# A change to a kernel

A Trainium2 kernel in raw Bass. Each change is traced through the code before it is run; then its result is given, and at the end why.

## The inputs

From the reference program:

~~~python
D_MODEL = 1024
BATCH = 1
SEQ = 512
DEPTH = 1
N_META = 16
BLOCK = 128
WINDOW = 128
HEAD_DIM = 64
A_HEADS = D_MODEL // 256
A_V_DIM = 2 * HEAD_DIM
A_WIDTH = A_HEADS * A_V_DIM
B_HEADS = D_MODEL // 128
B_KV_HEADS = max(1, B_HEADS // 4)
B_GROUP = B_HEADS // B_KV_HEADS
B_WIDTH = B_HEADS * HEAD_DIM
D_FF = -(-8 * D_MODEL // (3 * 256)) * 256
EPS = 1e-6
QA_W = A_HEADS * 2 * HEAD_DIM
KA_W = A_HEADS * 2 * HEAD_DIM
VA_W = A_WIDTH
QB_W = B_WIDTH
KB_W = B_KV_HEADS * HEAD_DIM
VB_W = B_KV_HEADS * HEAD_DIM
GATE_W = D_MODEL
PROJ_W = QA_W + KA_W + VA_W + QB_W + KB_W + VB_W + 2 * GATE_W
DEPTH_2 = 2
N_A_LAYERS = (DEPTH_2 + 1) // 2
N_C_LAYERS = DEPTH_2 // 2
D_FF_2 = 4 * D_MODEL
NEG = -1e30
CONV_WIDTH = D_MODEL // 2
CONV_GROUPS = 8
CONV_K = 3
MLA_HEADS = 8
MLA_NOPE = 64
MLA_ROPE = 32
MLA_V = 64
MLA_KV_RANK = 256
MLA_Q_RANK = 3 * MLA_KV_RANK
ROPE_THETA = 10000.0
MLA_Q_BLOCK = 128
A_IN = 3 * CONV_WIDTH + MLA_Q_RANK + MLA_KV_RANK + MLA_ROPE
NSA_HEADS = 16
def setup_inputs(seed=0):
    out = dict(first_inputs(seed))
    for name, value in second_inputs(seed + 1).items():
        if name != "x":
            out[name + "_2"] = value
    return out
def setup_inputs(seed=0):
    import zlib
    import numpy as np
    out = dict(_drawn_inputs(seed))
    spreads = {}
    factors = {'subln_gain': 3.862,
     'sink_logits': 8.0,
     'a_q_norm_2': 8.0,
     'a_kv_norm_2': 4.289,
     'c_cmp_pe_k_2': 8.0}
    for name, (base, spread) in spreads.items():
        noise = np.random.default_rng([zlib.crc32(name.encode()), seed]).standard_normal(out[name].shape)
        drawn = base * np.exp(spread * noise) if base else spread * noise
        out[name] = __import__('jax').numpy.asarray(drawn.astype(out[name].dtype))
    for name, factor in factors.items():
        out[name] = (out[name] * factor).astype(out[name].dtype)
    return out
~~~

## The kernel

This version passes the check below. Parts that the changes do not touch are left out, as marked.

~~~python
from collections import defaultdict
from contextlib import ExitStack
import numpy as np
import concourse.bass as bass
from concourse import mybir
from concourse.alu_op_type import AluOpType as ALU
ACT = mybir.ActivationFunctionType
AX = mybir.AxisListType
F32 = mybir.dt.float32
F16 = mybir.dt.float16
BF16 = mybir.dt.bfloat16
P = 128
T = 512
NQ = T // P
M = 16
TM = T + M
D = 1024
KD = D // P
HD = 64
# ... lines 20 to 23 left out
EPS = 1e-6
WS = 64.0
NEG = -1e30
NCMP = 31
NCP = 32
# ... lines 29 to 36 left out
LEAD = 4
LEADS = ("qa", "ffgu", "cv", "up0", "kvc", "up1")
SIX = ("ffgu", "cv", "up0", "up1")
# ... lines 40 to 42 left out
        self.name, self.kind, self.n, self.k, self.width, self.o0, self.tau0 = name, kind, n, k, width, o0, tau0
    def tile(self, j, k):
        if self.name in LEADS and j < LEAD:
            return self.tau0 + k * LEAD + j
        return self.tau0 + (j * self.k + k if self.kind == "T" else k * self.width)
class Plan:
    def __init__(self):
        self.st, self.order = {}, []
        self.o = self.tau = self.ms = 0
        self.out_ms, self.unit_ms, self.out_tau, self.marks = [], {}, [], set()
        for name, kind, n, k, width in STAGES:
# ... lines 54 to 66 left out
            else:
                for t in range(n):
                    for kk in range(k):
                        tau = self.tau + kk * width
                        last = kk == k - 1
# ... lines 72 to 83 left out
        self.bank, self.before = [], []
        turn, last = 0, {}
# ... lines 86 to 124 left out
STAGES = (
# ... lines 126 to 129 left out
    + [("wo", "T", KD, KD, 1), ("ffgu", "T", 2 * KFF1, KD, 1), ("ffd", "T", KD, KFF1, 1),
# ... lines 131 to 136 left out
       ("cwo", "T", KD, KD, 1), ("up1", "T", KFF2, KD, 1), ("dn1", "T", KD, KFF2, 1)]
)
RHS = [("x0", 8), ("qa", 4), ("qb", 4), ("ka", 4), ("kb", 1), ("ya", 4), ("yb", 4), ("mrg", 8), ("x1", 8), ("ff", KFF1), ("xb", 8), ("conv", 4),
       ("ckv", 2), ("cq", 6), ("kr", 1), ("kn", 4), ("qr", 2), ("qn", 4), ("ymla", 4), ("p1", 8), ("h0", KFF2), ("p2", 8), ("z", 4), ("pe", 1),
       ("ks", 2), ("kw", 2), ("hid", 2), ("q2", 8), ("ynsa", 8), ("p3", 8), ("h1", KFF2)]
SRC = [("mrg", 8), ("ff", KFF1), ("xb", 8), ("conv", 4), ("p1", 8), ("h0", KFF2), ("p2", 8), ("hid", 2),
       ("p3", 8), ("h1", KFF2), ("out", 8)]
# ... lines 144 to 150 stand in the diff
BAND = (((0, 0, 0, 2 * P), (3, 2 * P, 2 * P, 2 * P)), ((1, 0, 0, 3 * P),), ((2, 0, P, 3 * P),))
class Kind:
    def __init__(self, name, tiles, branches, pre, nat, keys, extra, rhs):
        self.name, self.tiles, self.branches, self.pre = name, tiles, branches, pre
        self.nat, self.keys, self.extra, self.rhs = nat, keys, extra, rhs
# ... lines 156 to 164 left out
        self.last = half == 1 and b == kind.branches - 1
# ... lines 166 to 221 left out
        return t if t is not None and t.kind.name in ("diff", "win") else None
# ... lines 223 to 240 left out
        last = {}
# ... lines 242 to 250 left out
        for _, _, c in r.pre:
# ... lines 252 to 323 left out
    for _ in range(3):
# ... lines 325 to 365 left out
CONSTANTS, KEEP_TO = const_columns()
# ... lines 367 to 378 left out
def build_program(nc, x_in, stream, consts, params, aux, out):
    ctx = ExitStack()
    with ctx:
        def sb(name, shape, dt=F32):
            return ctx.enter_context(nc.sbuf_tensor(name, shape, dt))
        def sem(name):
            return ctx.enter_context(nc.semaphore(name))
# ... lines 386 to 388 left out
        X = sb("X", [P, KD, TM])
        xx = sb("xx", [P, KD, 2, TM], F16)
        xx32 = xx[:, :, :, :].rearrange("p a b c -> p (a b c)").bitcast(F32).rearrange("p (a b) -> p a b", a=KD)
        xa = [xx[:, :, 0, :], xx[:, :, 1, :]]
        sq = sb("sq", [P, 2, TM])
        acc = sb("acc", [P, TM])
        rs = sb("rs", [P, TM])
        rn = sb("rn", [P, NQ + 1])
        rt = sb("rt", [P, 2, NQ + 1])
        diag = sb("diag", [P, TM])
        rsq = sb("rsq", [P, T])
        rnk = sb("rnk", [P, NQ])
        tmp = sb("tmp", [P, 4, T])
        src = sb("src", [P, 2, T])
        ident = sb("ident", [P, P])
# ... lines 404 to 409 left out
        ones = sb("ones", [P, P])
# ... lines 411 to 429 left out
        ARENA = 20800
# ... lines 431 to 464 left out
        ya4, _ = view(qd0, [4, 2, T], F16)
        yb4, _ = view(qw0, [4, 2, T], F16)
        ya_, yb_ = ([a[:, :, x, :] for x in range(2)] for a in (ya4, yb4))
        mg, at = pair(0, [KD, T])
        ffh, at = pair(0, [KFF2, T])
        stage_c, _ = view(ARENA - KEEP_TO, [KEEP_TO])
        cos, at = view(0, [T])
        sin, at = view(at, [T])
        mx, at = pair(at, [KD, T])
# ... lines 474 to 478 left out
        vpad, _ = view(at, [2 + T])
# ... lines 480 to 495 left out
        cbias_t, _ = view(at, [4, T])
# ... lines 497 to 502 left out
        m_att, _ = view(6080, [8, T])
# ... lines 504 to 550 left out
        pT = ctx.enter_context(nc.psum_tensor("pT", [P, 2, 512], F32))
        pO = ctx.enter_context(nc.psum_tensor("pO", [P, 2, 512], F32))
# ... lines 553 to 561 left out
        mm_done = sem("mm_done")
        evicted = sem("evicted")
        computed = sem("computed")
        rhs_hi = sem("rhs_hi")
        rhs_ready = sem("rhs_ready")
        squared = sem("squared")
        sq_summed = sem("sq_summed")
        norm_mm = sem("norm_mm")
        mean_ready = sem("mean_ready")
        rstd_ready = sem("rstd_ready")
        diag_ready = sem("diag_ready")
        norm_wide = sem("norm_wide")
        rs_ready = sem("rs_ready")
        dve_chain = sem("dve_chain")
# ... lines 576 to 614 left out
        S = PL.st
        def pcol(name, k=0, n=1):
            a = PARAM[name][0]
            return par[:, a + k:a + k + n]
        def out_bank(o):
            b = PL.bank[o]
            return pS[:, b, :] if b < 4 else (pT, pO)[b - 4][:, 0, :]
        def pe_bank(c):
            return (pO, pT)[c][:, 1, 0:1]
        def rope_bank(n):
            return (pT, pO, pT)[n][:, 0, :]
        def nat_bank(c):
            return ring_bank(NAT_BANK[c])
        def ring_bank(b):
# ... lines 629 to 634 stand in the diff
        @block.gpsimd
        def _(pool):
            pool.wait_ge(basics_ready, 1)
            def norm_power(name, meta=False):
                pool.wait_ge(mean_ready, NORM[name] + 1)
                if meta:
                    pool.tensor_tensor(rt[0:M, 1, NQ:NQ + 1], rt[0:M, 0, NQ:NQ + 1], half_neg[0:M, 0:1], ALU.pow)
                pool.tensor_tensor(rt[:, 1, 0:NQ], rt[:, 0, 0:NQ], half_neg[:, 0:NQ], ALU.pow).then_inc(rstd_ready, 1)
# ... lines 643 to 664 left out
            pool.wait_ge(mm_done, PL.out_ms[S["ffd"].o0 + KD - 1])
            pool.wait_ge(rstd_ready, NORM["xb"] + 1)
# ... lines 667 to 681 left out
        def _(pe):
            unit = [-1]
            def weights(tau, n=1):
                u = tau // TPU
                if u != unit[0]:
                    pe.wait_ge(lo_split, u + 1)
                    unit[0] = u
                a = (tau % TPU) * P
                return w_hi[:, u % WR, a:a + n * P], w_lo[:, u % WR, a:a + n * P]
# ... lines 691 to 701 stand in the diff
                    wh, wl = weights(tau)
                    ah, al = rhs(0, k), rhs(1, k)
                    f, l = k == 0, k == s.k - 1
                    if meta is not None:
                        mps, mr = meta
                        pe.matmul(mps, wh, mr(0, k), start=f, stop=False)
                        pe.matmul(mps, wh, mr(1, k), start=False, stop=False)
                        pe.matmul(mps, wl, mr(0, k), start=False, stop=l)
                    pe.matmul(ps, wh, ah, start=f, stop=False)
                    pe.matmul(ps, wh, al, start=False, stop=False)
                    mm = pe.matmul(ps, wl, ah, start=False, stop=l)
                    if (tau, 0) in PL.marks:
                        mm.then_inc(mm_done, 1)
            def out_N(s, lhs, meta=None):
                w = s.width * P
                for t in range(NQ):
# ... lines 718 to 720 left out
                    for k in range(s.k):
                        tau = s.tile(0, k)
                        wh, wl = weights(tau, s.width)
# ... lines 724 to 730 left out
                        mm = pe.matmul(ps, lhs(1, k)[:, a], wh, start=False, stop=l)
                        if (tau, t) in PL.marks:
                            mm.then_inc(mm_done, 1)
            def of(a):
                return lambda q, k: a[q][:, k, 0:T]
            xr = of(xa)
# ... lines 737 to 759 stand in the diff
                    pe.matmul(pO[0:M, 1, 4:5], acc[:, T:TM], ones[:, 0:1], start=True, stop=True)
                for t in range(NQ):
# ... lines 762 to 774 stand in the diff
                    pe.wait_ge(nat_exped, last[1])
                elif last is not None:
                    pe.wait_ge(lse_rows, last[1])
            def extra_scores(kind, n, c):
                ring_free("nat", c)
                ps = nat_bank(c)
                for tile in range(2 * KINDS[kind].tiles):
                    for qi in (range(NQ) if kind != "nsa" else (n,)):
# ... lines 783 to 789 left out
                        mm = pe.matmul(ps[:, at:at + w], q2[:, qs], k2[:, k0:k0 + w], start=False, stop=True)
                mm.then_inc(nat_scored, 1)
            def nat_scores(t, i):
# ... lines 793 to 797 left out
                for qi, c0, k0, n in t.nat[i]:
# ... lines 799 to 802 left out
                    if t.kind.name == "win":
                        b0 = P - qi * P + k0
                        mm = pe.matmul(ps[:, c0:c0 + n], sident[:, 4 * t.half + t.j, :], near[:, b0:b0 + n], start=False, stop=True)
                    elif t.kind.name == "diff":
                        mm = pe.matmul(ps[:, d:d + P], sident[:, 2 * t.j + 1, :], near[:, P:2 * P], start=False, stop=True)
                    else:
                        mm = pe.matmul(ps[:, d:d + P], identb[:, :], causal[:, :], start=False, stop=True)
                mm.then_inc(nat_scored, 1)
            def key_scores(t, i):
# ... lines 812 to 817 left out
                if i == len(t.keys):
                    k0, w = (KC0, NCP) if t.kind.name == "nsa" else (KM0, KM0)
                    for half in range(2):
                        blk = 2 * (t.j % 2) + half if t.kind.name == "nsa" else half
                        at = k0 - w * blk
                        for x, (q, k) in enumerate(extra_passes(t.kind.name, 2 * t.j + half)):
                            mm = pe.matmul(ps, k[:, at:at + P], q, start=half == 0 and x == 0, stop=half == 1 and x == 1)
                    mm.then_inc(key_scored, 1)
                    return
                for kb, c0, q0, n in t.keys[i]:
# ... lines 828 to 831 left out
                    if t.kind.name == "win":
                        b0 = P - kb * P + q0
                        mm = pe.matmul(ps[:, c0:c0 + n], sident[:, 4 * t.half + t.j, :], near[:, b0:b0 + n], start=False, stop=True)
                    elif t.kind.name == "diff":
                        mm = pe.matmul(ps[:, d:d + P], sident[:, 2 * t.j + 1, :], near[:, P:2 * P], start=False, stop=True)
                    else:
                        mm = pe.matmul(ps[:, d:d + P], causal[:, :], identb[:, :], start=False, stop=True)
# ... lines 839 to 861 left out
            def turn_lse(t):
# ... lines 863 to 869 left out
                for qi in range(NQ):
                    mm = pe.transpose(t16[:, qi * P:(qi + 1) * P], lse_cols[:, qi, :], identh[:, :])
# ... lines 872 to 908 left out
            pe.wait_ge(rs_ready, 1)
# ... lines 910 to 913 left out
            pe.wait_ge(evicted, S["qb"].o0 + 2)
            out_N(S["vb"], full, meta=pO[0:M, 0, 0:P])
            pe.wait_ge(tables_ready, 1)
            pe.wait_ge(evicted, S["vb"].o0 + NQ)
# ... lines 918 to 921 left out
            for n in range(KD):
# ... lines 923 to 926 left out
                out_T(S[f"mrg_a{n}"], 0, of(ya_))
                out_T(S[f"mrg_b{n}"], 0, of(yb_))
            for j in range(KD):
                out_T(S["wo"], j, of(mg), rhs_wait=None if j else PL.r["mrg"])
            lead(S["ffgu"], "x1", "ffgu")
# ... lines 932 to 939 stand in the diff
            for j in range(2):
                out_T(S["ckv"], j, xr)
            out_T(S["kr"], 0, xr)
            norm_sum("ckv")
            out_T(S["cq"], 0, xr)
            norm_spread("ckv")
            def rope(n, o):
                pe.wait_ge(evicted, o + 1)
# ... lines 948 to 961 left out
            out_T(S["qr"], 0, of(cqs), rhs_wait=PL.r["cq"])
# ... lines 963 to 965 left out
            rope(2, S["qr"].o0 + 1)
            for j in range(4):
                out_T(S["qn"], j, of(cqs))
            pe.wait_ge(zeroed, ZERO_MLA)
            pe.wait_ge(rope_laid, 16 * 12)
            pe.wait_ge(evicted, S["qn"].o0 + 1)
# ... lines 972 to 986 stand in the diff
                out_T(S["kw"], j, xr)
            pe.wait_ge(rhs_ready, PL.r["ks"])
            for c, name in enumerate(("ck1", "cv1")):
                s = S[name]
                bank_free(s.o0)
                ps = out_bank(s.o0)[:, 0:2 * NCMP].rearrange("p (a n) -> p a n", a=2)
                bs = pe_bank(c)
                for k in range(CL):
                    tau = s.tile(0, k)
                    wh, wl = weights(tau)
# ... lines 997 to 1004 left out
                    mm = pe.matmul(ps, wl, rh, start=False, stop=l)
                    if (tau, 0) in PL.marks:
                        mm.then_inc(mm_done, 1)
# ... lines 1008 to 1010 left out
            out_T(S["ck2"], 0, lambda q, k: hid[q][:, 0, 0:2 * NCMP], n_cols=2 * NCMP, rhs_wait=PL.r["hid"])
# ... lines 1012 to 1014 left out
            wh, wl = weights(s.tau0)
            for a in range(2):
# ... lines 1017 to 1020 left out
                mm = pe.matmul(ps, hh, wl, start=False, stop=True)
            mm.then_inc(mm_done, 1)
            out_N(S["gt"], full)
            pe.wait_ge(evicted, S["gt"].o0 + NQ)
            pe.wait_ge(rhs_ready, PL.r["q2"] + 8)
            pe.wait_ge(aux_loaded, 16 * 10)
# ... lines 1027 to 1034 stand in the diff
            n_hi = [0]
            stop = [S["mrg_ga0"].tau0]
            def split_hi(tau_last, look=LOOK + 1, most=WR):
                need, most = tau_last // TPU + 1, n_hi[0] + most
                while n_hi[0] < min(max(need, min(need + look, stop[0] // TPU)), max(need, most)):
                    u = n_hi[0]
                    act.wait_ge(raw_loaded[u % RAW], 16 * (u // RAW + 1))
                    if u >= WR:
                        act.wait_ge(mm_done, PL.unit_ms[u - WR])
                    act.activation(w_hi[:, u % WR, :], w_raw[:, u % RAW, :], ACT.Copy, scale=WS).then_inc(hi_split, 1)
                    n_hi[0] += 1
            def out_of(s, j=0):
                split_hi(PL.out_tau[s.o0 + j], most=splits(s, j))
            def hi(r, dst, a, scale=1.0):
                act.activation(dst, a, ACT.Identity, scale=scale).then_inc(rhs_hi, 1)
            def hi_parts(name, dst):
                for n, (a, j) in enumerate(dst):
# ... lines 1052 to 1061 stand in the diff
                to = rs if to is None else to
                if meta:
                    act.activation(to[:, T:TM], pO[:, 1, 8:8 + M], ACT.Copy, scale=f)
                act.activation(to[:, 0:T], pT[:, 1, :], ACT.Copy, scale=f).then_inc(rs_ready, 1)
            def head_parts(name, j, dst):
                out_of(S[name], j)
                act.wait_ge(evicted, S[name].o0 + j + 1)
                for half in range(2):
                    rows = head_rows(half)
                    ins = act.activation(dst(half)[rows], src[rows, j % 2, :], ACT.Identity)
                ins.then_inc(rhs_hi, 1)
# ... lines 1073 to 1075 left out
            def nat_exp(c):
                t, i = CHUNKS[c]
                act.wait_ge(nat_maxed, c + 1)
                for qi, c0, k0, n in t.nat[i]:
                    a = nat_bank(c)[:, c0:c0 + n]
                    x = 4 * t.b + qi
                    ins = act.activation(a, a, ACT.Exp, bias=stat(st_max, t)[:, x:x + 1], accum_out=stat(st_sum, t)[:, x:x + 1])
                ins.then_inc(nat_exped, 1)
            def key_exp(t, i):
# ... lines 1085 to 1088 left out
                else:
                    act.wait_ge(key_scored, u + 1)
                    a = pS[:, u % 3, :]
                    if i < len(t.keys):
                        _, c0, _, n = t.keys[i][-1]
# ... lines 1094 to 1195 left out
            for n in range(KD):
                for c, name in enumerate(("ga", "gb")):
                    s = S[f"mrg_{name}{n}"]
                    out_of(s)
                    act.wait_ge(evicted, s.o0 + 1)
                    act.activation(tmp[:, c, :], tmp[:, c, :], ACT.Tanh, scale=0.5).then_inc(act_out, 1)
                out_of(S[f"mrg_a{n}"])
                out_of(S[f"mrg_b{n}"])
                act.wait_ge(computed, PL.s["mrg"] + n + 1)
                hi(PL.r["mrg"] + n, mg[0][:, n, :], src[:, n % 2, :], 0.5 / WS)
            for n in range(KD):
                out_of(S["wo"], n)
                act.wait_ge(evicted, S["wo"].o0 + n + 1)
# ... lines 1209 to 1211 left out
            for n in range(KFF1):
                out_of(S["ffgu"], 2 * n)
                act.wait_ge(evicted, S["ffgu"].o0 + 2 * n + 1)
                act.activation(tmp[:, 1, :], tmp[:, 0, :], ACT.Tanh, scale=0.5).then_inc(act_out, 1)
                out_of(S["ffgu"], 2 * n + 1)
                act.wait_ge(computed, PL.s["ff"] + n + 1)
                hi(PL.r["ff"] + n, ffh[0][:, n, :], src[:, n % 2, :])
            for n in range(KD):
# ... lines 1220 to 1226 stand in the diff
                square(PL.q["xb"] + n, X[:, n, 0:T])
            norm_copy("xb")
            for n in range(4):
                for j in range(3):
                    out_of(S["cv"], 3 * n + j)
                act.wait_ge(computed, PL.s["conv"] + n + 1)
                hi(PL.r["conv"] + n, mx[0][:, n, :], src[:, n % 2, :])
            for name, n_, dst in (("ckv", 2, cks), ("cq", 6, cqs)):
                for n in range(n_):
                    out_of(S[name], n)
                    act.wait_ge(evicted, S[name].o0 + n + 1)
# ... lines 1238 to 1256 left out
                act.wait_ge(rope_done, 2 + j)
                hi(PL.r["qr"] + j, qrp[0][:, j, :], qr[:, j, :])
            for j in range(4):
                head_parts("qn", j, lambda half: qm[:, 0, 2 * j + half, :])
# ... lines 1261 to 1271 stand in the diff
                    act.wait_ge(computed, PL.s[p_name] + n + 1)
                    hi(PL.r[p_name] + n, xa[0][:, n, 0:T], X[:, n, 0:T], pcol(g_in, n))
                    square(PL.q[p_name] + n, X[:, n, 0:T])
            def mlp(lay, p_in, h):
                norm_copy(p_in)
                for n in range(KFF2):
                    out_of(S[f"up{lay}"], n)
                    act.wait_ge(computed, PL.s[h] + n + 1)
# ... lines 1280 to 1284 left out
            for j in range(4):
                out_of(S["kvc"], j)
                act.wait_ge(evicted, S["kvc"].o0 + j + 1)
# ... lines 1288 to 1293 left out
            for c, name in enumerate(("ck1", "cv1")):
                out_of(S[name], 0)
                act.wait_ge(tanh_in, 1 + c + 1)
                act.activation(tmp[:, 2, 0:2 * NCMP], tmp[:, 2, 0:2 * NCMP], ACT.Tanh,
                               scale=0.7978845608028654).then_inc(act_out, 1)
                act.wait_ge(computed, PL.s["hid"] + c + 1)
# ... lines 1300 to 1318 left out
        def _(dve):
            n_lo = [0]
            stop = [S["mrg_ga0"].tau0]
            chain = [0]
            last_lo = [0]
            def formed(s, j):
                split_lo(PL.out_tau[s.o0 + j], look=0)
                dve.wait_ge(mm_done, PL.out_ms[s.o0 + j])
            def link(ins):
                chain[0] += 1
                return ins.then_inc(dve_chain, 1)
            def sync():
                dve.wait_ge(dve_chain, chain[0])
# ... lines 1332 to 1339 left out
            def out_of(s, j=0):
                o = s.o0 + j
                split_lo(PL.out_tau[o], most=splits(s, j))
                dve.wait_ge(mm_done, PL.out_ms[o])
                return out_bank(o)
            def lo(r, dst, a, h, scale=1.0):
                last_lo[0] = r + 1
                dve.wait_ge(rhs_hi, r + 1)
                dve.scalar_tensor_tensor(out=dst, in0=a, scalar=scale, in1=h, op0=ALU.mult,
                                         op1=ALU.subtract).then_inc(rhs_ready, 1)
            def add_square(name, k, n=T):
# ... lines 1351 to 1360 stand in the diff
                    link(dve.tensor_scalar(rt[0:M, 0, NQ:NQ + 1], pO[0:M, 1, 4:5], 1.0 / n, EPS, ALU.mult, ALU.add))
                dve.tensor_scalar(rt[:, 0, 0:NQ], pO[:, 1, 0:NQ], 1.0 / n, EPS, ALU.mult, ALU.add).then_inc(mean_ready, 1)
# ... lines 1363 to 1368 stand in the diff
                if meta:
                    link(dve.tensor_scalar(rn[0:M, NQ:NQ + 1], rt[0:M, 1, NQ:NQ + 1], 1.0 / WS, None, ALU.mult))
# ... lines 1371 to 1377 stand in the diff
                norm_done(name)
            def evict(s, j, dst, r=rs):
                ps = out_of(s, j)
                dve.tensor_tensor(dst, ps, r[:, 0:T], ALU.mult).then_inc(evicted, 1)
            def evict_scaled(s, j, dst, f, r=rs):
                ps = out_of(s, j)
                dve.scalar_tensor_tensor(out=dst, in0=ps, scalar=f, in1=r[:, 0:T], op0=ALU.mult,
                                         op1=ALU.mult).then_inc(evicted, 1)
            def evict_N(s, t, dst, w, rcol):
                ps = out_of(s, t)
                dve.tensor_scalar(dst, ps[:, 0:w], rcol, None, ALU.mult).then_inc(evicted, 1)
            def parts_of(name, dst, f=1.0, rcol=None, r=rs):
                s, r0 = S[name], PL.r[name]
                for n in range(len(dst) + 1):
                    if n < len(dst):
# ... lines 1393 to 1398 left out
                        if rcol is not None:
                            ins = dve.tensor_scalar(to, ps[:, 0:w], rcol[:, n:n + 1], None, ALU.mult)
                        elif f != 1.0:
                            ins = dve.scalar_tensor_tensor(out=to, in0=ps, scalar=f, in1=r[:, 0:T], op0=ALU.mult,
                                                           op1=ALU.mult)
                        else:
                            ins = dve.tensor_tensor(to, ps, r[:, 0:T], ALU.mult)
                        ins.then_inc(evicted, 1)
# ... lines 1407 to 1415 left out
            def head_lo(r, hi_, lo_, again, j):
                dve.wait_ge(rhs_hi, r + 1)
                last_lo[0] = r + 1
                for half in range(2):
                    rows = head_rows(half)
                    ins = dve.tensor_tensor(lo_(half), src[rows, j % 2, :], hi_(half)[rows], ALU.subtract)
                for half in range(2):
                    if again is not None:
                        ins = dve.tensor_copy(again(half), hi_(half)[head_rows(half)])
# ... lines 1425 to 1631 left out
            link(dve.tensor_copy(ident[:, :], stage_c[:, CONST["ident"][0]:CONST["ident"][1]]))
# ... lines 1633 to 1636 left out
            dve.tensor_copy(identb[:, :], table("ident"))
            dve.tensor_copy(identh[:, :], table("ident"))
# ... lines 1639 to 1641 left out
                dve.tensor_scalar(sident[:, h, :], table("ident"), 2.0 ** -(h + 1), None, ALU.mult)
# ... lines 1643 to 1697 left out
            for n in range(KD):
                for c, name in enumerate(("ga", "gb")):
                    evict(S[f"mrg_{name}{n}"], 0, tmp[:, c, :])
                for c, name in enumerate(("a", "b")):
# ... lines 1702 to 1704 left out
                    dve.scalar_tensor_tensor(out=tmp[:, 2 + c, :], in0=tmp[:, c, :], scalar=1.0, in1=ps, op0=ALU.add,
                                             op1=ALU.mult).then_inc(evicted, 1)
                moved(s, 0)
                dve.tensor_tensor(src[:, n % 2, :], tmp[:, 2, :], tmp[:, 3, :], ALU.add).then_inc(computed, 1)
                lo(PL.r["mrg"] + n, mg[1][:, n, :], src[:, n % 2, :], mg[0][:, n, :], 0.5 / WS)
            def residual(s, n, f):
                ps = out_of(s, n)
                dve.scalar_tensor_tensor(out=X[:, n, 0:T], in0=ps, scalar=f, in1=X[:, n, 0:T], op0=ALU.mult,
                                         op1=ALU.add).then_inc(evicted, 1)
# ... lines 1714 to 1721 left out
            for n in range(KFF1):
                evict(s, 2 * n, tmp[:, 0, :])
                evict(s, 2 * n + 1, tmp[:, 2, :])
                dve.wait_ge(act_out, 17 + n + 1)
                link(dve.scalar_tensor_tensor(out=tmp[:, 3, :], in0=tmp[:, 1, :], scalar=1.0, in1=tmp[:, 0, :],
                                              op0=ALU.add, op1=ALU.mult))
# ... lines 1728 to 1743 stand in the diff
            norm("xb")
            link(dve.memset(vpad[:, 0:2], 0.0))
            s = S["cv"]
            for n in range(4):
# ... lines 1748 to 1760 left out
                dve.tensor_tensor(src[:, n % 2, :], tmp[:, 2, :], tmp[:, 0, :], ALU.mult).then_inc(computed, 1)
                lo(PL.r["conv"] + n, mx[1][:, n, :], src[:, n % 2, :], mx[0][:, n, :])
            def latent(name, n, dst):
                evict(S[name], n, src[:, n % 2, :])
                if name == "cq" and n == 0:
                    dve.wait_ge(norm_mm, NORM["ckv"] + 1)
                add_square(name, n)
                lo(PL.r[name] + n, dst[1][:, n, :], src[:, n % 2, :], dst[0][:, n, :], pcol("g_" + name, n))
            def rope(n):
# ... lines 1770 to 1776 left out
                dve.tensor_tensor(a, tmp[:, 0, :], tmp[:, 1, :], ALU.add).then_inc(rope_done, 1)
# ... lines 1778 to 1793 left out
            for t in range(NQ):
                ps = out_of(S["vm"], t).rearrange("p (j a d) -> p j a d", j=4, a=2)
                for half in range(2):
                    ins = dve.tensor_scalar(vzm[:, t, :, 2 * half * HD:(2 * half + 1) * HD], ps[:, :, half, :], rnk[:, t:t + 1], None,
                                            ALU.mult)
                ins.then_inc(evicted, 1)
            for j in range(2):
                moved(S["qr"], j)
                rope(1 + j)
                lo(PL.r["qr"] + j, qrp[1][:, j, :], qr[:, j, :], qrp[0][:, j, :])
            head_parts("qn", 4, lambda j, half: qm[:, 0, 2 * j + half, :], lambda j, half: qm[head_rows(half), 1, 2 * j + half, :],
# ... lines 1805 to 1826 stand in the diff
                for n in range(KFF2 + 1):
                    if n < KFF2:
                        evict(s, n, tmp[:, n % 2, :])
                        moved(s, n)
                        dve.scalar_tensor_tensor(out=src[:, n % 2, :], in0=tmp[:, n % 2, :], scalar=0.0,
                                                 in1=tmp[:, n % 2, :], op0=ALU.max, op1=ALU.mult).then_inc(computed, 1)
# ... lines 1833 to 1849 left out
            for c, name in enumerate(("ck1", "cv1")):
# ... lines 1851 to 1853 left out
                dve.tensor_scalar(tmp[:, 0, 0:nc2], ps[:, 0:nc2], 1.0 / WS, cst[:, c:c + 1], ALU.mult,
                                  ALU.add).then_inc(evicted, 1)
# ... lines 1856 to 1869 left out
            for t in range(NQ):
                ps = out_of(S["vv"], t).rearrange("p (c d) -> p c d", d=2 * HD)
                for half in range(2):
                    to = vz[:, t, :, :].rearrange("p b (g d) -> p (b g) d", g=2)[:, :, 2 * HD * half:2 * HD * half + HD]
                    ins = dve.tensor_scalar(to, ps[:, :, HD * half:HD * (half + 1)], rn[:, t:t + 1], None, ALU.mult)
# ... lines 1875 to 1885 left out
            for g in range(4):
                rows = head_rows(g % 2)
                link(dve.tensor_copy(kc1[aux_part(g % 2), g, kcs], kc1[rows, g, kcs]))
                ins = dve.tensor_tensor(kc2[rows, g, kcs], tmp[rows, 0, g // 2 * NCMP:(g // 2 + 1) * NCMP], kc1[rows, g, kcs],
# ... lines 1890 to 1894 left out
            for gp in range(2):
                for blk in range(4):
                    g = 2 * gp + blk % 2
                    ins = dve.tensor_scalar(vcz[blk * NCP:blk * NCP + NCMP, 2 * gp + blk // 2, blk % 2 * HD:(blk % 2 + 1) * HD],
# ... lines 1899 to 1989 left out
        cols = slice(n * P, (n + 1) * P)
# ... lines 1991 to 2021 left out
    cwo = i["c_w_out_2"][0].reshape(16, HD, D)
    s["cwo"] = np.concatenate([cwo[nsa_head(j, half)] for j in range(N_YC) for half in range(2)], 0)
    for lay in range(2):
# ... lines 2025 to 2049 left out
    for lay in range(2):
# ... lines 2051 to 2053 left out
def kernel(**inputs):
# ... lines 2055 to 2061 left out
    args = [nc.dram_tensor(n, a.shape, F32 if a.dtype == np.float32 else F16, kind="ExternalInput").ap()
            for n, a in arrays.items()]
    args.append(nc.dram_tensor("out_t", (P, KD, T), F32, kind="ExternalOutput").ap())
# ... lines 2065 to 2068 left out
~~~

## The check

Each version is built for the chip and then run in the instruction-level simulator with its race detector on. The run must end, and the outputs must be finite and agree with the reference within bounds. A version can fail by a data race, a semaphore race, a deadlock, NaN or inf, wrong values, a read of memory that it has not written, or a refusal by the build. The simulator fills memory that was never written with NaN and refuses most reads of bytes that still belong to an earlier tile. The race detector takes semaphore waits and drains, with what follows from them, as order. Queue order serves between TensorE's matmuls and transposes, except in the row-tile case below; on another engine it does not order a compute instruction's write after an earlier compute instruction's read, whatever the distance. It also counts as data races, when nothing orders them, two engines on one PSUM bank and 32-partition quadrant, reads included; two matmuls from different row tiles of one tiling mode into one bank and quadrant; and two Pool instructions in which different Q7 cores both read or both write the same 16 partitions, the cores being counted from each operand's start partition. A wait on an engine's compute instruction covers its earlier compute instructions. Most reads of SBUF or PSUM bytes last written under another tensor's name are refused, padding included.

## Change 1, to the kernel above

~~~diff
--- before.py
+++ after.py
@@ -144,7 +144,20 @@
 SQUARES = [("x0", 8), ("x1", 8), ("x2", 8), ("xb", 8), ("ckv", 2), ("cq", 6), ("ma", 8), ("p1", 8),
            ("mb", 8), ("p2", 8), ("mc", 8), ("p3", 8), ("md", 8)]
 NORM = {n: i for i, (n, _) in enumerate(SQUARES)}
+DIRECT = ("x2", "ma", "mb", "mc", "md")
+LAGGED = ("p1", "p2", "p3")
+COPIED = {n: i for i, n in enumerate(n for n, _ in SQUARES if n not in DIRECT)}
 PL = Plan()
+def square_slots():
+    slot, freed, last = [], [], {}
+    for name, n in SQUARES:
+        for k in range(n):
+            x = k % (4 if name in LAGGED else 2)
+            freed.append(last.get(x, 0))
+            last[x] = len(slot) + 1
+            slot.append(x)
+    return slot, freed
+SQ_SLOT, SQ_FREED = square_slots()
 CAUSAL_NAT = (((3, 0, 0, 4 * P),), ((2, 0, 0, 3 * P), (0, 3 * P, 0, P)), ((1, 0, 0, 2 * P),))
 CAUSAL_KEYS = (((0, 0, 0, 4 * P),), ((1, 0, P, 3 * P), (3, 3 * P, 3 * P, P)), ((2, 0, 2 * P, 2 * P),))
 FULL = tuple(((n, 0, 0, T),) for n in range(NQ))
@@ -629,6 +642,9 @@
             return pT[:, b - 1, :] if b else pS[:, 3, :]
         def y_bank(y):
             return pO[:, y % 2, :]
+        def square_at(q, n=T):
+            x = SQ_SLOT[q]
+            return sq[:, x, 0:n] if x < 2 else tmp[:, x, 0:n]
         def m_view(m, n):
             return m_att[:, n, :] if m == "mc" else xx32[:, n, 0:T]
         block = ctx.enter_context(nc.Block())
@@ -691,11 +707,13 @@
             def bank_free(o):
                 if PL.before[o] >= 0:
                     pe.wait_ge(evicted, PL.before[o] + 1)
-            def out_T(s, j, rhs, n_cols=T, meta=None, rhs_wait=None):
+            def out_T(s, j, rhs, n_cols=T, meta=None, rhs_wait=None, inside=None):
                 o = s.o0 + j
                 bank_free(o)
                 ps = out_bank(o)[:, 0:n_cols]
                 for k in range(s.k):
+                    if inside is not None and k == s.k - 4:
+                        inside()
                     if rhs_wait is not None:
                         pe.wait_ge(rhs_ready, rhs_wait + k + 1)
                     tau = s.tile(j, k)
@@ -737,23 +755,32 @@
             def lead(s, name, then):
                 r = PL.r[name]
                 for k in range(s.k):
-                    pe.wait_ge(rhs_ready, r + k + 1)
+                    pe.wait_ge(rhs_hi, r + k + 1)
                     for j in range(LEAD):
                         o = s.o0 + j
                         if k == 0:
                             bank_free(o)
-                        tau = s.tile(j, k)
-                        wh, wl = weights(tau)
+                        wh, wl = weights(s.tile(j, k))
                         ps = out_bank(o)
                         pe.matmul(ps, wh, xa[0][:, k, 0:T], start=k == 0, stop=False)
                         pe.matmul(ps, wl, xa[0][:, k, 0:T], start=False, stop=False)
-                        mm = pe.matmul(ps, wh, xa[1][:, k, 0:T], start=False, stop=k == s.k - 1)
+                    pe.wait_ge(rhs_ready, r + k + 1)
+                    for j in range(LEAD):
+                        tau = s.tile(j, k)
+                        wh, wl = weights(tau)
+                        mm = pe.matmul(out_bank(s.o0 + j), wh, xa[1][:, k, 0:T], start=False, stop=k == s.k - 1)
                         if (tau, 0) in PL.marks:
                             mm.then_inc(mm_done, 1)
-                norm_sum(name, name == "x0")
-                out_T(S[then], (LEAD if then in SIX else 0), xr)
-                norm_spread(name, name == "x0")
-                out_T(S[then], (LEAD if then in SIX else 0) + 1, xr)
+                j = LEAD if then in SIX else 0
+                if name in LAGGED:
+                    out_T(S[then], j, xr)
+                    norm_sum(name)
+                    out_T(S[then], j + 1, xr, inside=lambda: norm_spread(name))
+                else:
+                    norm_sum(name, name == "x0")
+                    out_T(S[then], j, xr)
+                    norm_spread(name, name == "x0")
+                    out_T(S[then], j + 1, xr)
             def norm_sum(name, meta=False):
                 pe.wait_ge(sq_summed, PL.q[name] + dict(SQUARES)[name])
                 if meta:
@@ -762,13 +789,27 @@
                     mm = pe.matmul(pO[:, 1, t:t + 1], acc[:, t * P:(t + 1) * P], ones[:, 0:1], start=True, stop=True)
                 mm.then_inc(norm_mm, 1)
             def norm_spread(name, meta=False):
-                pe.wait_ge(diag_ready, NORM[name] + 1)
+                pe.wait_ge(diag_ready, 2 * NORM[name] + 2)
                 if meta:
                     pe.matmul(pO[:, 1, 8:8 + M], ones[0:M, :], diag[0:M, T:TM], start=True, stop=True)
                 pe.matmul(pT[:, 1, :], ones[:, :], diag[:, 0:T], start=True, stop=True).then_inc(norm_wide, 1)
-            def norm(name, meta=False):
-                norm_sum(name, meta)
-                norm_spread(name, meta)
+            def early_sum(name):
+                pe.wait_ge(sq_summed, PL.q[name] + KD - 1)
+                for t in range(NQ):
+                    pe.matmul(pO[:, 1, t:t + 1], acc[:, t * P:(t + 1) * P], ones[:, 0:1], start=t == 0, stop=False,
+                              skip_group_check=True)
+            def direct_norm(name):
+                q = PL.q[name] + KD - 1
+                pe.wait_ge(squared, q + 1)
+                for t in range(NQ):
+                    mm = pe.matmul(pO[:, 1, t:t + 1], square_at(q)[:, t * P:(t + 1) * P], ones[:, 0:1], start=False, stop=True,
+                                   skip_group_check=True)
+                mm.then_inc(norm_mm, 1)
+                for x in range(2):
+                    cols = slice(2 * x * P, 2 * (x + 1) * P)
+                    pe.wait_ge(diag_ready, 2 * NORM[name] + x + 1)
+                    mm = pe.matmul(pT[:, 1, cols], ones[:, :], diag[:, cols], start=True, stop=True)
+                mm.then_inc(norm_wide, 1)
             def ring_free(which, key):
                 last = RING_FREE[which, key]
                 if last is not None and last[0] == "nat":
@@ -932,8 +973,9 @@
             for j in range(LEAD + 2, 2 * KFF1):
                 out_T(S["ffgu"], j, xr)
             for j in range(KD):
-                out_T(S["ffd"], j, of(ffh), rhs_wait=None if j else PL.r["ff"])
-            norm("x2")
+                out_T(S["ffd"], j, of(ffh), rhs_wait=None if j else PL.r["ff"],
+                      inside=None if j < KD - 1 else lambda: early_sum("x2"))
+            direct_norm("x2")
             lead(S["cv"], "xb", "cv")
             for j in range(LEAD + 2, 12):
                 out_T(S["cv"], j, xr)
@@ -972,15 +1014,16 @@
             attention(RUNS["mla"])
             pe.wait_ge(rhs_ready, PL.r["p1"])
             for j in range(KD):
-                out_T(S["awo"], j, of(mx))
-            norm("ma")
+                out_T(S["awo"], j, of(mx), inside=None if j < KD - 1 else lambda: early_sum("ma"))
+            direct_norm("ma")
             def mlp(lay, p_in, h, m):
                 lead(S[f"up{lay}"], p_in, f"up{lay}")
                 for j in range(LEAD + 2, KFF2):
                     out_T(S[f"up{lay}"], j, xr)
                 for j in range(KD):
-                    out_T(S[f"dn{lay}"], j, of(ffh), rhs_wait=None if j else PL.r[h])
-                norm(m)
+                    out_T(S[f"dn{lay}"], j, of(ffh), rhs_wait=None if j else PL.r[h],
+                          inside=None if j < KD - 1 else lambda: early_sum(m))
+                direct_norm(m)
             mlp(0, "p1", "h0", "mb")
             lead(S["kvc"], "p2", "ks")
             for j in range(2):
@@ -1027,8 +1070,8 @@
             attention(RUNS["nsa"])
             pe.wait_ge(rhs_ready, PL.r["p3"])
             for j in range(KD):
-                out_T(S["cwo"], j, xr)
-            norm("mc")
+                out_T(S["cwo"], j, xr, inside=None if j < KD - 1 else lambda: early_sum("mc"))
+            direct_norm("mc")
             mlp(1, "p3", "h1", "md")
         @block.scalar
         def _(act):
@@ -1052,10 +1095,10 @@
                     out_of(S[name], n)
                     act.wait_ge(evicted, S[name].o0 + n + 1)
                     hi(PL.r[name] + n, a[0][:, j, :], src[:, n % 2, 0:a[0].shape[2]])
-            def square(q, a, n=T):
-                if q >= 2:
-                    act.wait_ge(sq_summed, q - 1)
-                act.activation(sq[:, q % 2, 0:n], a, ACT.Square).then_inc(squared, 1)
+            def square(q, a, n=T, scale=1.0):
+                if SQ_FREED[q]:
+                    act.wait_ge(sq_summed, SQ_FREED[q])
+                act.activation(square_at(q, n), a, ACT.Square, scale=scale).then_inc(squared, 1)
             def norm_copy(name, after_mm=True, meta=False, to=None):
                 act.wait_ge(norm_wide, NORM[name] + 1)
                 f = 1.0 / WS if after_mm else 1.0
@@ -1220,7 +1263,6 @@
                 out_of(S["ffd"], n)
                 act.wait_ge(evicted, S["ffd"].o0 + n + 1)
                 square(PL.q["x2"] + n, X[:, n, 0:T])
-            norm_copy("x2", after_mm=False)
             for n in range(KD):
                 act.wait_ge(computed, PL.s["xb"] + n + 1)
                 hi(PL.r["xb"] + n, xa[0][:, n, 0:T], X[:, n, 0:T], pcol("g_pre0", n))
@@ -1261,11 +1303,14 @@
             act.preload_act_table_set("natural_log_exp_and_others")
             attention(RUNS["mla"], {"mla": [mx[0][:, 4:8, :], mx[1][:, 4:8, :]]}, S["awo"].tau0, S["cwo"].tau0)
             def post_norm(s, m, g_in=None, p_name=None):
-                for n in range(KD):
+                for n in range(KD - 1):
                     out_of(s, n)
                     act.wait_ge(evicted, s.o0 + n + 1)
                     square(PL.q[m] + n, m_view(m, n))
-                norm_copy(m, after_mm=False)
+                o = s.o0 + KD - 1
+                out_of(s, KD - 1)
+                act.wait_ge(mm_done, PL.out_ms[o])
+                square(PL.q[m] + KD - 1, out_bank(o), scale=1.0 / WS)
                 if p_name is None:
                     return
                 for n in range(KD):
@@ -1351,10 +1396,10 @@
                 q = PL.q[name] + k
                 dve.wait_ge(squared, q + 1)
                 if k == 0:
-                    dve.tensor_copy(acc[:, 0:n], sq[:, q % 2, 0:n]).then_inc(sq_summed, 1)
+                    dve.tensor_copy(acc[:, 0:n], square_at(q, n)).then_inc(sq_summed, 1)
                 else:
                     dve.wait_ge(sq_summed, q)
-                    dve.tensor_tensor(acc[:, 0:n], acc[:, 0:n], sq[:, q % 2, 0:n], ALU.add).then_inc(sq_summed, 1)
+                    dve.tensor_tensor(acc[:, 0:n], acc[:, 0:n], square_at(q, n), ALU.add).then_inc(sq_summed, 1)
             def norm_rstd(name, n=D, meta=False, to=None):
                 dve.wait_ge(norm_mm, NORM[name] + 1)
                 if meta:
@@ -1363,6 +1408,8 @@
                 dve.wait_ge(rstd_ready, NORM[name] + 1)
                 for t in range(NQ):
                     ins = dve.tensor_scalar(diag[:, t * P:(t + 1) * P], ident[:, :], rt[:, 1, t:t + 1], None, ALU.mult)
+                    if t == 1:
+                        ins.then_inc(diag_ready, 1)
                 if meta:
                     ins = dve.tensor_scalar(diag[0:M, T:TM], ident[0:M, 0:M], rt[0:M, 1, NQ:NQ + 1], None, ALU.mult)
                 ins.then_inc(diag_ready, 1)
@@ -1371,7 +1418,19 @@
                 if to is not None:
                     link(dve.tensor_scalar(to[:, 0:NQ], rt[:, 1, 0:NQ], 1.0 / WS, None, ALU.mult))
             def norm_done(name):
-                dve.wait_ge(rs_ready, NORM[name] + 1)
+                dve.wait_ge(rs_ready, COPIED[name] + 1)
+                sync()
+            def direct_norm(name, meanwhile=None):
+                dve.wait_ge(norm_mm, NORM[name] + 1)
+                dve.tensor_scalar(rt[:, 0, 0:NQ], pO[:, 1, 0:NQ], 1.0 / D, EPS, ALU.mult, ALU.add).then_inc(mean_ready, 1)
+                if meanwhile is not None:
+                    meanwhile()
+                dve.wait_ge(rstd_ready, NORM[name] + 1)
+                for t in range(NQ):
+                    ins = dve.tensor_scalar(diag[:, t * P:(t + 1) * P], ident[:, :], rt[:, 1, t:t + 1], None, ALU.mult)
+                    ins.then_inc(diag_ready if t % 2 else dve_chain if t else sq_summed, 1)
+                chain[0] += 1
+                dve.wait_ge(norm_wide, NORM[name] + 1)
                 sync()
             def norm(name, **kw):
                 norm_rstd(name, **kw)
@@ -1728,16 +1787,17 @@
                 sync()
                 dve.tensor_tensor(src[:, n % 2, :], tmp[:, 3, :], tmp[:, 2, :], ALU.mult).then_inc(computed, 1)
                 lo(PL.r["ff"] + n, ffh[1][:, n, :], src[:, n % 2, :], ffh[0][:, n, :])
-            for n in range(KD + 1):
-                if n < KD:
-                    residual(S["ffd"], n, 0.5 / WS)
-                if n:
+            for n in range(KD):
+                if n == KD - 1:
                     add_square("x2", n - 1)
-            norm("x2")
+                residual(S["ffd"], n, 0.5 / WS)
+                if 0 < n < KD - 1:
+                    add_square("x2", n - 1)
+            direct_norm("x2")
             for n in range(KD + 1):
                 if n < KD:
                     dve.scalar_tensor_tensor(out=X[:, n, 0:T], in0=X[:, n, 0:T], scalar=pcol("g_fin", n),
-                                             in1=rs[:, 0:T], op0=ALU.mult, op1=ALU.mult).then_inc(computed, 1)
+                                             in1=pT[:, 1, :], op0=ALU.mult, op1=ALU.mult).then_inc(computed, 1)
                 if n:
                     lo(PL.r["xb"] + n - 1, xa[1][:, n - 1, 0:T], X[:, n - 1, 0:T], xa[0][:, n - 1, 0:T], pcol("g_pre0", n - 1))
                     add_square("xb", n - 1)
@@ -1805,22 +1865,32 @@
                        None, MLA_SCALE)
             attention(RUNS["mla"], {"mla": [mx[0][:, 4:8, :], mx[1][:, 4:8, :]]}, S["awo"].tau0, S["cwo"].tau0)
             def post_norm(s, m, g_post, next_, g_in=None):
-                for n in range(KD + 1):
-                    if n < KD:
-                        ps = out_of(s, n)
-                        dve.tensor_scalar(m_view(m, n), ps, 1.0 / WS, None, ALU.mult).then_inc(evicted, 1)
+                def taken(n):
+                    dve.tensor_scalar(m_view(m, n), out_bank(s.o0 + n), 1.0 / WS, None, ALU.mult).then_inc(evicted, 1)
+                def last_taken():
+                    dve.wait_ge(squared, PL.q[m] + KD)
+                    taken(KD - 1)
+                for n in range(KD - 1):
+                    out_of(s, n)
+                    taken(n)
                     if n:
                         add_square(m, n - 1)
-                norm(m)
+                add_square(m, KD - 2)
+                out_of(s, KD - 1)
+                direct_norm(m, last_taken)
                 for n in range(KD + 1):
                     if n < KD:
                         link(dve.scalar_tensor_tensor(out=tmp[:, n % 2, :], in0=m_view(m, n), scalar=pcol(g_post, n),
-                                                      in1=rs[:, 0:T], op0=ALU.mult, op1=ALU.mult))
+                                                      in1=pT[:, 1, :], op0=ALU.mult, op1=ALU.mult))
+                    if n and g_in is not None:
+                        lo(PL.r[next_] + n - 1, xa[1][:, n - 1, 0:T], X[:, n - 1, 0:T], xa[0][:, n - 1, 0:T], pcol(g_in, n - 1))
+                    if n < KD:
                         sync()
                         dve.tensor_tensor(X[:, n, 0:T], X[:, n, 0:T], tmp[:, n % 2, :], ALU.add).then_inc(computed, 1)
-                    if n and g_in is not None:
-                        lo(PL.r[next_] + n - 1, xa[1][:, n - 1, 0:T], X[:, n - 1, 0:T], xa[0][:, n - 1, 0:T], pcol(g_in, n - 1))
-                        add_square(next_, n - 1)
+                    if g_in is not None and 3 <= n < KD - 1:
+                        add_square(next_, n - 3)
+                for n in range(KD - 4, KD if g_in is not None else 0):
+                    add_square(next_, n)
             def mlp(lay, p_in, h, m):
                 norm(p_in)
                 s = S[f"up{lay}"]
~~~

### Trace

1. Hunks in order.
 - Tables DIRECT, LAGGED, COPIED, SQ_SLOT, SQ_FREED: slot k%2, or k%4 for p1, p2, p3.
 - `square_at`: slots 0,1 in `sq`, slots 2,3 in `tmp[:,2]`, `tmp[:,3]`.
 - `out_T` gains `inside`, called before k = s.k-4.
 - `lead`: hi products after `rhs_hi`, lo products after `rhs_ready`; for LAGGED names the sum moves after output j, and the spread goes inside output j+1.
 - PE `norm` is replaced by `early_sum` and `direct_norm` on `pO[:,1]` and `pT[:,1]`; `diag_ready` counts 2 per norm.
 - ACT: `square` waits from the table, takes a scale, and reads PSUM for the last post-norm square; `norm_copy` goes for five names.
 - DVE: `direct_norm`, with the multiplier read from `pT[:,1,:]`; `lo` and `add_square` are reordered.

2. Does `sq_summed` still count one per square? A direct norm sums k=0..6 through `add_square` (7 increments), and the t=0 diag instruction gives the eighth. `"diag_ready if t % 2 else dve_chain if t else sq_summed"`: t=0 sq_summed, t=1 diag_ready, t=2 dve_chain, t=3 diag_ready. The eighth comes after DVE's `norm_mm` wait, so PE has finished reading slot 1. `chain[0] += 1` matches t=2. Counts agree.

3. `diag_ready`: the old path increments at t=1 and at the last instruction, and `norm_spread` waits 2N+2. The direct path waits 2N+1 for columns 0:256 and 2N+2 for 256:512. In x0 the meta instruction is the last and carries the second increment. Consistent for all 13 norms.

4. `rs_ready`: copies remain for x0, x1, xb, ckv, cq, p1, p2, p3, numbered 0..7 by COPIED in SQUARES order; `norm_done` waits COPIED+1. The printed `pe.wait_ge(rs_ready, 1)` is still x0.

5. PSUM accumulation in `pO[:,1]`. `early_sum` has start only at t=0. The Trainium skill's PSUM page says that such a matmul clears the has_written bits of the whole bank over the quadrants written; columns 1..3 then find clear bits and overwrite. `direct_norm` adds with start=False to columns whose bits are set. In between, PE only finishes the current output, whose bank is pS or index 0 of pT/pO, so nothing clears the bits. On pT, the second half's start clears bits but not data, and neither half accumulates.

6. Does `early_sum` meet an old reader of `pO[:,1]`? It waits sq_summed ≥ q+7, a DVE increment after all earlier means and y evacuations by DVE. `add_square` itself waits on ACT's `squared`, so earlier ACT reads are covered too.

7. Can `early_sum` deadlock? x2: PE stops in ffd output 7 at k=18 until q+7. DVE at n=7 runs `add_square("x2", 6)` before `residual(7)`; that needs ACT's square 6, which needs residual 6 and so output 6. Output 7 is not needed. If PE lacks lo weights for output 7, DVE reaches `out_of` after add 6 and splits them. post_norm likewise adds KD-2 before `out_of(s, KD-1)`. The look-ahead constants are left out.

8. Last post-norm square. ACT waits mm_done for output 7 and reads `out_bank(o)`. DVE reads that bank only in `last_taken`, after `squared` ≥ q+8, and increments evicted then, so PE's `bank_free` is after both. DVE's mean read is in `pO[:,1]`, another bank. `m_view(7)` is written before the diag instructions; `sync()` on t=2 covers it before the n=7 read.

9. DVE reading `pT[:,1,:]`: SBUF in0, one PSUM input, SBUF scalar, legal for VectorE. It comes after norm_wide. The next PE write to that bank waits for diag_ready of the next norm, issued by DVE after the loop; ACT's next `norm_copy` follows that.

10. Four-slot squares, p1: k=0 waits for m's k=6, k=1 for m's k=7 (t=0), k=2 and k=3 have 0. Are `tmp[:,2]`, `tmp[:,3]` still in use then? ACT first waits `computed` n+1, which covers DVE's earlier accesses, and the loop writes only tmp 0 and 1. k=4 needs sum 0, k=5 sum 1, k=6 sum 2, k=7 sum 3. DVE adds 0..3 at n=3..6, then 4..7 after the loop. `lo(7)` at n=8 needs ACT's hi(7), behind square 6, which needs sum 2, done at n=5. No cycle. For md, `range(4, 0)` is empty.

11. The moved `lo(n-1)` sits between the product n and `sync`. It writes `xa[1]` block n-1, whose m_view read was synced a trip earlier. rhs_hi orders it after X[n-1] was written. ACT's hi(n) waits `computed`, after m_view(n) was read.

12. `lead` with rhs_hi: r+k+1 is the index that `lo` already waits on. Marks still fall on the last product of each tile, in tau order, so ring release stays sound. Calling `weights` twice may repeat a smaller lo_split wait only.

13. LAGGED spread inside output j+1. Now PE must run k=0..3 of that output while DVE sits in `norm` until rs_ready. It needs a sixth bank and tiles 40..43 already split, where tile 39 sufficed. Bank: codes 0..5 give six; `pe.wait_ge(evicted, S["qb"].o0 + 2)` before writing `pO[0:M, 0, ...]` suggests that a lead's following pair uses indices 4 and 5, and SIX names the wide stages. The bank table is left out. Split depth: LOOK, TPU, WR and `splits` are left out, so no shortage can be shown.

14. Removing PE's `norm`: all its printed callers are converted; lines 948 to 961 are left out.

15. Weighing: the counts, bank uses and slot reuse close. The riskiest new access is PE accumulating onto `early_sum`'s columns; start only at t=0 and the absence of any other matmul in that bank close it. The remaining exposure is a hang from step 13, which no printed line shows. The forecast is a pass.

Verdict before the run: it passes the check (chance of passing: 73 in 100).

### Result

The version passed the check. It also gave the right result on a Trainium2 chip.

## Why change 1 passed

A near version deadlocked:

~~~text
DeadlockException: Deadlock detected!
simulate(): machine quiescent with 43 timeline(s) still parked — deadlock:
  core 0 I-13081: parked on SemWait { wait: SyncWait { sync_type: semaphore, id: 115, ant_name: Some("evicted"), wait_mode: sem_ge_imm, wait_value: Some(113), wait_reg: None }, receive_overhead_ns: 4 }
  core 0 I-16614: parked on SemWait { wait: SyncWait { sync_type: semaphore, id: 114, ant_name: Some("mm_done"), wait_mode: sem_ge_imm, wait_value: Some(142), wait_reg: None }, receive_overhead_ns: 7 }
[cut]
~~~

From that version to this one:

~~~diff
--- before.py
+++ after.py
@@ -1788,8 +1788,9 @@
                 dve.tensor_tensor(src[:, n % 2, :], tmp[:, 3, :], tmp[:, 2, :], ALU.mult).then_inc(computed, 1)
                 lo(PL.r["ff"] + n, ffh[1][:, n, :], src[:, n % 2, :], ffh[0][:, n, :])
-            for n in range(KD + 1):
-                if n < KD:
-                    residual(S["ffd"], n, 0.5 / WS)
-                if 0 < n < KD:
+            for n in range(KD):
+                if n == KD - 1:
+                    add_square("x2", n - 1)
+                residual(S["ffd"], n, 0.5 / WS)
+                if 0 < n < KD - 1:
                     add_square("x2", n - 1)
             direct_norm("x2")
~~~

The easiest place to break is the sum that PE now starts inside the last output. `early_sum("x2")` runs at `k == s.k - 4` of ffd output 7 and waits for `sq_summed` at `PL.q[name] + KD - 1`, that is seven sums, k = 0 to 6. DVE must issue sum 6 before anything that waits for output 7 to finish. The passing loop does so: at `n == KD - 1` it calls `add_square("x2", n - 1)` first, then `residual`.

The near version called `residual` first on that trip. `residual` waits on `mm_done` for output 7, PE sits inside output 7 until sum 6, and sum 6 stands behind the residual on DVE. Likely the `mm_done` wait for 142 is that residual and the `evicted` wait for 113 is ACT before square 7; the message names the semaphores but gives the instructions only as numbers. If ffd starts at output 105 (21 projection outputs, 32 mrg, 8 wo, 44 ffgu, partly left out), `S["ffd"].o0 + 7 + 1` is 113.

The rule comes from the code: a producer may not be queued behind a wait that its consumer can satisfy only after it has the producer's result. `post_norm` keeps the same order, `add_square(m, KD - 2)` before `out_of(s, KD - 1)`. The mid-accumulation columns hold because only t = 0 has start, as the has_written rule in the Trainium skill requires.

The trace in hindsight. The forecast was right. Step 7 decided it: it found that DVE adds square 6 before `residual(7)` and that this add needs only output 6, the very order the near version lacked. Its k = 18 recounts, since 2816 / 128 = 22 and 22 - 4 = 18. Steps 7 and 13 left the look-ahead, bank table and split depth open, step 13 guessed at the sixth bank from one wait, and step 14 left possible callers in unprinted lines; the pass shows that none of these stops this build.

To carry over. When part of a reduction is moved inside the last output's matmul loop on PE, check that the engine feeding it issues the awaited sum before its own wait on that output.
